# A change to a kernel

A Trainium2 kernel in raw Bass. Each change is traced through the code before it is run; then its result is given, and at the end why.

## The inputs

From the reference program:

~~~python
D_MODEL = 1024
BATCH = 1
SEQ = 512
DEPTH = 2
CHUNK = 64
N_A_LAYERS = DEPTH // 2
N_B_LAYERS = DEPTH - N_A_LAYERS
EPS = 1e-6
SGU_BLOCK = 128
SGU_WIDTH = 2 * D_MODEL
SGU_GROUPS = 8
SGU_GROUP_DIM = SGU_WIDTH // SGU_GROUPS
N_HEADS = 16
HEAD_DIM = D_MODEL // N_HEADS
Q_BLOCK = 128
N_GROUPS = 4
EXPERTS_PER_GROUP = 8
N_EXPERTS = N_GROUPS * EXPERTS_PER_GROUP
TOP_K = 2
D_EXPERT = D_MODEL // 2
EXPERT_BLOCK = 128
kernel_name = "yoco_gmlp_fox_hmoe_trunk"
_drawn_inputs = setup_inputs
def setup_inputs(seed: int = 0) -> dict:
    key = jax.random.key(seed)
    ks = jax.random.split(key, 32)
    def nrm(k, shape, scale):
        return jax.random.normal(k, shape, jnp.float32) * scale
    def gain(k, shape):
        return 1.0 + 0.02 * jax.random.normal(k, shape, jnp.float32)
    NA, NB, L = N_A_LAYERS, N_B_LAYERS, DEPTH
    return {
        "x": nrm(ks[0], (BATCH, SEQ, D_MODEL), 1.0),
        "a_norm": gain(ks[1], (NA, D_MODEL)),
        "a_w_in": nrm(ks[2], (NA, D_MODEL, 2 * SGU_WIDTH), D_MODEL ** -0.5),
        "a_b_in": nrm(ks[3], (NA, 2 * SGU_WIDTH), 0.01),
        "a_v_norm": gain(ks[4], (NA, SGU_WIDTH)),
        "a_w_s": nrm(ks[5], (NA, SGU_GROUPS, SGU_BLOCK, SGU_BLOCK), SGU_BLOCK ** -0.5),
        "a_b_s": gain(ks[6], (NA, SGU_GROUPS, SGU_BLOCK)),
        "a_w_out": nrm(ks[7], (NA, SGU_WIDTH, D_MODEL), SGU_WIDTH ** -0.5),
        "kv_norm": gain(ks[8], (D_MODEL,)),
        "kv_w": nrm(ks[9], (D_MODEL, 2 * D_MODEL + N_HEADS), D_MODEL ** -0.5),
        "kv_b_f": nrm(ks[10], (N_HEADS,), 0.01),
        "k_norm": gain(ks[11], (HEAD_DIM,)),
        "b_norm": gain(ks[12], (NB, D_MODEL)),
        "b_w_qg": nrm(ks[13], (NB, D_MODEL, 2 * D_MODEL), D_MODEL ** -0.5),
        "q_norm": gain(ks[14], (NB, HEAD_DIM)),
        "b_w_out": nrm(ks[15], (NB, D_MODEL, D_MODEL), D_MODEL ** -0.5),
        "m_norm": gain(ks[16], (L, D_MODEL)),
        "m_w_group": nrm(ks[17], (L, D_MODEL, N_GROUPS), D_MODEL ** -0.5),
        "m_b_group": nrm(ks[18], (L, N_GROUPS), 0.01),
        "m_w_expert": nrm(ks[19], (L, D_MODEL, N_EXPERTS), D_MODEL ** -0.5),
        "m_b_expert": nrm(ks[20], (L, N_EXPERTS), 0.01),
        "m_w1": nrm(ks[21], (L, N_EXPERTS, D_MODEL, D_EXPERT), D_MODEL ** -0.5),
        "m_w3": nrm(ks[22], (L, N_EXPERTS, D_MODEL, D_EXPERT), D_MODEL ** -0.5),
        "m_w2": nrm(ks[23], (L, N_EXPERTS, D_EXPERT, D_MODEL), D_EXPERT ** -0.5),
    }
def setup_inputs(seed=0):
    import zlib
    import numpy as np
    out = dict(_drawn_inputs(seed))
    spreads = {}
    factors = {'a_b_in': 2.969,
     'kv_norm': 3.213,
     'kv_b_f': 8.0,
     'k_norm': 8.0,
     'b_norm': 4.08,
     'q_norm': 5.244,
     'm_b_group': 3.181,
     'm_b_expert': 3.165}
    for name, (base, spread) in spreads.items():
        noise = np.random.default_rng([zlib.crc32(name.encode()), seed]).standard_normal(out[name].shape)
        drawn = base * np.exp(spread * noise) if base else spread * noise
        out[name] = __import__('jax').numpy.asarray(drawn.astype(out[name].dtype))
    for name, factor in factors.items():
        out[name] = (out[name] * factor).astype(out[name].dtype)
    return out
~~~

## The kernel

This version passes the check below. Parts that the changes do not touch are left out, as marked.

~~~python
from contextlib import ExitStack
import concourse.bass as bass
from concourse import mybir
F32 = mybir.dt.float32
I32 = mybir.dt.int32
BF16 = mybir.dt.bfloat16
F32R = mybir.dt.float32r
ALU = mybir.AluOpType
ACT = mybir.ActivationFunctionType
AX = mybir.AxisListType.X
P = 128
D = 1024
T = 512
NT = T // P
KD = D // P
# ... lines 16 to 19 left out
HEADS = 16
PAIRS = HEADS // 2
DH = D // HEADS
NG = 4
EPG = 8
NE = NG * EPG
DE = D // 2
KE = DE // P
NR = NG + NE
# ... lines 29 to 37 stand in the diff
          m_w1, m_w3, m_w2, out):
    with ExitStack() as ctx:
        def sb(name, shape, dt=F32):
            return ctx.enter_context(nc.sbuf_tensor(name, shape, dt))
        def sem(name):
# ... lines 43 to 49 stand in the diff
            full = sb(name, shape)
            return full, nc.alloc_sbuf_tensor_at(name + "_r", shape, F32R, offset=place)
        X = sb("X", [P, NT, D])
# ... lines 53 to 56 left out
        h_tok = H[:, :].rearrange("p (t k q) -> p t k q", t=NT, k=KD)
        hT = H[:, :].rearrange("p (k n) -> p k n", k=KD)
        TILE = KD * COL
        w1_sb = [EB[s][:, 0:TILE].rearrange("p (k n) -> p k n", k=KD) for s in range(NBUF)]
        w3_sb = [EB[s][:, TILE:2 * TILE].rearrange("p (k n) -> p k n", k=KD) for s in range(NBUF)]
        w2_sb = [EB[s][:, 2 * TILE:3 * TILE].rearrange("p (k n) -> p k n", k=KE) for s in range(NBUF)]
# ... lines 63 to 81 left out
        y_got = EB[2][:, 0:2 * TILE].rearrange("p (i n) -> p i n", i=2 * NT)
        PT = EB[0][:, 2 * TILE:3 * TILE].rearrange("p (h b n) -> p h b n", h=2, b=NT)
        def scr(a, b):
            return SCR[:, a:b]
        hrow = [scr(s * D, (s + 1) * D).rearrange("p (k q) -> p k q", k=KD) for s in range(2)]
        junk = scr(4 * D, 5 * D)
# ... lines 88 to 93 left out
        hTc = [scr(s * D, (s + 1) * D).rearrange("p (k q) -> p k q", k=KD) for s in range(2)]
        xg = scr(0, COL)
# ... lines 96 to 106 stand in the diff
            return scr(at[0] - n, at[0])
        lg = route(NT * NR).rearrange("p (t n) -> p t n", t=NT)
        el = route(NT * NE).rearrange("p (t n) -> p t n", t=NT)
        oh = [route(NT * NE).rearrange("p (t n) -> p t n", t=NT) for _ in range(2)]
        cand = route(NT * NE).rearrange("p (t n) -> p t n", t=NT)
        msum = route(NT * NE).rearrange("p (t n) -> p t n", t=NT)
# ... lines 113 to 131 stand in the diff
        rinv = sb("rinv", [P, NT])
        vss = sb("vss", [P, NT, 4])
# ... lines 134 to 138 left out
        eps = sb("eps", [P, 1])
# ... lines 140 to 142 left out
        wf = sb("wf", [P, KD, HEADS])
        bf_bc = sb("bf_bc", [P, HEADS])
        lf = sb("lf", [P, 3, NT * HEADS])
        wr = sb("wr", [P, KD, NR])
        br = sb("br", [P, NR])
        ident = sb("ident", [P, P])
        tri = sb("tri", [P, P])
        tri_in = sb("tri_in", [P, P])
        ones = sb("ones", [P, P])
# ... lines 152 to 154 left out
        iota_c = sb("iota_c", [P, CAP])
        thr7 = sb("thr7", [P, 8])
        ps = [ctx.enter_context(nc.psum_tensor(f"ps{i}", [P, COL], F32)) for i in range(8)]
# ... lines 158 to 163 stand in the diff
        tile_loaded = sems("tile_loaded", 2)
        w_hi = sem("w_hi")
        w_lo = sem("w_lo")
        h_lo = sem("h_lo")
        acc_ready = sem("acc_ready")
        dve_step = sem("dve_step")
        act_step = sem("act_step")
        norm = {}
        for n in ("a", "m0", "kv", "b", "m1"):
            norm[n] = {k: sem(f"{n}_{k}") for k in ("gain", "rms", "hrow", "tr", "ht")}
# ... lines 174 to 184 left out
        x_mixed = sem("x_mixed")
        route_exp_in = sem("route_exp_in")
        route_exp = sem("route_exp")
        moe = []
# ... lines 189 to 192 left out
            moe[l]["w13"] = sems(f"moe{l}_w13_", NBUF)
            moe[l]["w2"] = sems(f"moe{l}_w2_", NBUF)
            moe[l]["y_got"] = sems(f"moe{l}_y_got", NT)
# ... lines 196 to 222 left out
        x_attn = sem("x_attn")
# ... lines 224 to 234 left out
        T_V, T_U, T_O, T_K, T_VV, T_Q, T_G, T_WO = 0, 4, 8, 12, 14, 16, 18, 20
        G_V, G_U, G_K, G_VV, G_Q, G_WO = 0, 16, 32, 40, 48, 56
        def split_no(i):
            return i if i < T_G else i - (T_WO - T_G)
        H_LO = {"a": 0, "kv": 2 * NT, "b": 4 * NT}
        H_BACK = 6 * NT
# ... lines 241 to 246 stand in the diff
        @block.sync
        def _(sp):
            def load_tile(i):
                if i >= 2:
                    j = i - 2
                    if T_O <= j < T_K:
                        sp.wait_ge(out_done, 4 * (j - T_O + 1))
                    elif j >= T_G:
                        sp.wait_ge(g_done, 4 * (j - T_G + 1))
                    else:
# ... lines 257 to 299 stand in the diff
            sp.wait_ge(moe[0]["up"], ended)
            for i in range(T_K, T_K + 2):
                sp.dma_start(ring[i % 2], tiles[i]).then_inc(tile_loaded[i % 2], 16)
# ... lines 303 to 309 stand in the diff
                sp.wait_ge(moe[1]["combined"], 2 * t + 2)
                sp.dma_start(out[0, t * P:(t + 1) * P, :], X[:, t, :]).then_inc(stored, 16)
            sp.wait_ge(stored, 16 * NT)
        @block.gpsimd
        def _(pool):
            g = nc.gpsimd
            made = [0]
            def make(ins):
                made[0] += 1
                ins.then_inc(const_made, 1)
# ... lines 320 to 324 left out
            make(g.memset(mask_b[:, :], 0.0))
            make(g.memset(eps[:, :], EPS))
# ... lines 327 to 332 stand in the diff
            pool.wait_ge(const_made, made[0])
            for m in (ident, ident_b):
                g.affine_select(out=m[:, :], in_=m[:, :], compare_op=ALU.not_equal, fill=1.0, base=0,
                                pattern=[[-1, P]], channel_multiplier=1).then_inc(const_ready, 1)
            g.affine_select(out=tri[:, :], in_=tri[:, :], compare_op=ALU.is_ge, fill=0.0, base=-1,
                            pattern=[[1, P]], channel_multiplier=-1).then_inc(const_ready, 1)
            g.affine_select(out=tri_in[:, :], in_=tri_in[:, :], compare_op=ALU.is_ge, fill=0.0, base=0,
                            pattern=[[1, P]], channel_multiplier=-1).then_inc(const_ready, 1)
            g.affine_select(out=mask_b[:, :], in_=mask_b[:, :], compare_op=ALU.is_ge, fill=-BIG, base=0,
                            pattern=[[-1, P]], channel_multiplier=1).then_inc(const_ready, 1)
            def load_gain(n, src):
                pool.dma_start(gain[:, :], src.partition_broadcast(P)).then_inc(norm[n]["gain"], 16)
            def load_router(l):
                m = moe[l]
                pool.dma_start(wr[:, :, 0:NG], m_w_group[l].rearrange("(p k) n -> p k n", k=KD))\
                    .then_inc(m["router_loaded"], 16)
                pool.dma_start(wr[:, :, NG:NR], m_w_expert[l].rearrange("(p k) n -> p k n", k=KD))\
                    .then_inc(m["router_loaded"], 16)
                pool.dma_start(br[:, 0:NG], m_b_group[l].partition_broadcast(P)).then_inc(m["router_loaded"], 16)
                pool.dma_start(br[:, NG:NR], m_b_expert[l].partition_broadcast(P)).then_inc(m["router_loaded"], 16)
            def gather_outputs(l):
                m = moe[l]
                pool.wait_ge(m["y_complete"], 1)
# ... lines 356 to 362 stand in the diff
            pool.dma_start(spare[:, 2 * D:3 * D], a_b_s[0].rearrange("g t -> (g t)").partition_broadcast(P))\
                .then_inc(small_loaded, 16)
# ... lines 365 to 387 left out
            pool.wait_ge(norm["kv"]["hrow"], NT)
            load_gain("b", b_norm[0])
            pool.wait_ge(norm["b"]["hrow"], NT)
# ... lines 391 to 393 left out
        def _(act):
            a = nc.scalar
            done = [0]
            def then(ins):
# ... lines 398 to 409 stand in the diff
                        after_first()
                    for h in range(2):
                        act.wait_ge(norm[n]["tr"], 2 * t + h + 1)
                        a.activation(hT_hi[:, 4 * h:4 * h + 4, t * P:(t + 1) * P],
                                     turn_bank(n, t, h)[:, :].rearrange("p (k n) -> p k n", k=4), ACT.Copy)\
                            .then_inc(norm[n]["ht"], 1)
            def split_hi(j, loads, q0=0, q1=4):
                act.wait_ge(tile_loaded[j], 16 * loads)
                for q in range(q0, q1):
                    a.activation(ring_hi[j][:, 2 * q:2 * q + 2, :], ring[j][:, 2 * q:2 * q + 2, :], ACT.Copy)\
# ... lines 420 to 429 stand in the diff
                        act.wait_ge(norm[f"m{l}"]["tr"], 2 * t + h + 1)
# ... lines 431 to 456 stand in the diff
            stats("a", lambda t: (x_loaded[t], 16))
            transposed_rows("a", lambda: split_tile(0))
            with act.Fori(0, 2) as r:
                for j in range(2):
                    for t in range(NT):
# ... lines 462 to 465 left out
                        a.activation(junk[:, 0:COL], v_t, ACT.Square,
                                     accum_out=vss[:, t, bass.ds(r * 2 + j, 1)]).then_inc(vr_ready, 1)
# ... lines 468 to 471 left out
            a.activation(junk[:, 0:1], rms[:, 0:1], ACT.Copy).then_inc(vr_ready, 1)
            act.wait_ge(wst_ready, 2)
            for c in range(NC):
                g = G_U + c
                act.wait_ge(acc_ready, g + 1)
# ... lines 477 to 479 left out
                    .then_inc(u_ready, 1)
                if c % 4 == 1:
# ... lines 482 to 489 stand in the diff
                for j in range(8):
                    g, q = g0 + j, 8 * r + j
                    act.wait_ge(acc_ready, g + 1)
                    if q >= 2:
                        act.wait_ge(hss_ready, q - 1)
                    a.activation(sq[q % 2], ps[g % 2][:, :], ACT.Square).then_inc(sq_ready, 1)
# ... lines 496 to 558 left out
        def _(dve):
            v = nc.vector
            done = [0]
            def then(ins):
                done[0] += 1
                ins.then_inc(dve_step, 1)
                dve.wait_ge(dve_step, done[0])
            def scaled_rows(n, dst, stats=True, combine=None):
                m = norm[n]
                dve.wait_ge(m["gain"], 16)
                for t in range(NT):
                    if combine is not None:
                        combine(t)
                    if stats:
                        dve.wait_ge(m["rms"], t + 1)
                        then(v.reciprocal(rinv[:, t:t + 1], rms[:, t:t + 1]))
                    if dst is hrow and t >= 2:
                        dve.wait_ge(m["tr"], 2 * t - 2)
                    to = hrow[t % 2] if dst is hrow else h_tok[:, t]
                    v.scalar_tensor_tensor(to, X[:, t, :].rearrange("p (q k) -> p k q", k=KD), rinv[:, t:t + 1],
                                           gain[:, :].rearrange("p (q k) -> p k q", k=KD), ALU.mult, ALU.mult)\
                        .then_inc(m["hrow"], 1)
# ... lines 581 to 586 left out
            def split_lo(j, number, q0=0, q1=4):
                for q in range(q0, q1):
                    dve.wait_ge(w_hi, 4 * number + q + 1)
                    v.tensor_tensor(ring_lo[j][:, 2 * q:2 * q + 2, :], ring[j][:, 2 * q:2 * q + 2, :],
                                    ring_hi[j][:, 2 * q:2 * q + 2, :].bitcast(F32), ALU.subtract).then_inc(w_lo, 1)
            def split_tile(i, q0=0, q1=4):
                split_lo(i % 2, split_no(i), q0, q1)
# ... lines 594 to 597 left out
            def first_of_max(vals, top, n, onehot):
                then(v.tensor_reduce(top, vals, AX, ALU.max))
                then(v.tensor_tensor(cand[:, :, 0:n], vals, bc(top, n), ALU.is_equal))
                then(v.tensor_tensor(cand[:, :, 0:n], cand[:, :, 0:n], over_t(iota_m[:, 0:n], n), ALU.mult))
# ... lines 602 to 618 stand in the diff
                then(v.tensor_scalar(pen, pen, BIG, -BIG, ALU.mult, ALU.add))
                v.tensor_tensor(ohg, glog, bc(gmax, NG), ALU.subtract).then_inc(route_exp_in, 1)
# ... lines 621 to 626 left out
                v.tensor_tensor(dexp, m2, m1, ALU.subtract).then_inc(route_exp_in, 1)
                v.tensor_tensor(msum, oh[0], oh[1], ALU.add).then_inc(m["lists_in"], 1)
# ... lines 629 to 633 left out
                v.tensor_tensor(w12[:, 4:8], w12[:, 0:4], dexp, ALU.mult).then_inc(m["step"], 1)
                dve.wait_ge(m["step"], 1)
                dve.wait_ge(m["lists_out"], 1)
                then(v.tensor_copy(cn[0:NE, 0:1], ps[6][0:NE, 0:1]))
# ... lines 638 to 663 stand in the diff
                dve.wait_ge(m["gath"], 1)
                v.tensor_copy(xg, ps[1][:, :]).then_inc(m["xg"], 1)
# ... lines 666 to 669 left out
                with dve.Fori(0, total) as n:
                    dve.wait_ge(m["silu"], n + 1)
                    v.tensor_tensor(hid[0:CAP, :], silu[CAP:P, :], ps[0][CAP:P, :], ALU.mult).then_inc(m["hid"], 1)
# ... lines 673 to 680 left out
                    def link(ins, k):
                        ins.then_inc(m["step"], 1)
                        dve.wait_ge(m["step"], 2 * n + k + 1)
# ... lines 684 to 727 left out
            for c in range(NC):
# ... lines 729 to 736 left out
                    .then_inc(gated, 1)
                if c % 4 == 1 and c >= 4:
# ... lines 739 to 751 stand in the diff
            scaled_rows("kv", hrow, combine=lambda t: combine(0, t + 1) if t + 1 < NT else None)
            for t in range(NT):
# ... lines 754 to 794 left out
            for u in range(n_units + 3):
# ... lines 796 to 814 left out
                if 1 <= u <= n_units:
# ... lines 816 to 819 left out
                    for h in range(2):
                        v.tensor_scalar(Pr[:, q % 3, h, 0:w], Pr[:, q % 3, h, 0:w], rrec[:, q % 3, h:h + 1], 0.5,
                                        ALU.mult, ALU.mult).then_inc(p_ready, 1)
# ... lines 823 to 828 left out
                if u >= 3 and (u - 3) % NT == NT - 1:
                    c = (u - 3) // NT
                    dve.wait_ge(o_done, c + 1)
                    dve.wait_ge(g_out, c + 1)
# ... lines 833 to 845 stand in the diff
        @block.tensor
        def _(pe):
            mm = nc.tensor.matmul
# ... lines 849 to 868 left out
            def transpose_rows(n, t, rows):
                m = norm[n]
                pe.wait_ge(m["hrow"], t + 1)
                for h in range(2):
                    if t >= 1:
                        pe.wait_ge(m["ht"], 2 * (t - 1) + h + 1)
                    for j in range(4):
                        last = nc.tensor.transpose(ps[2 + h][:, j * P:(j + 1) * P], rows[:, 4 * h + j, :], ident[:, :])
                    last.then_inc(m["tr"], 1)
            def project(i, g0, bank_free):
                wait_split(i)
                for t in range(NT):
# ... lines 881 to 884 left out
                    last.then_inc(acc_ready, 1)
            def project_transposed(i, g0, bank_free):
                wait_split(i)
                for j in range(4):
                    g = g0 + j
                    bank_free(g)
                    for k in range(KD):
# ... lines 892 to 928 stand in the diff
                        for h in range(2):
                            last = mm(ps[1][h * CAP:(h + 1) * CAP, :], S[:, c, :],
# ... lines 931 to 937 left out
                def expert(s, loads, r0, r1):
                    with pe.Fori(r0, r1) as n:
# ... lines 940 to 948 left out
                        for k in range(KE):
                            last = nc.tensor.transpose(ps[2][:, k * P:(k + 1) * P], hid[:, k:DE:KE], ident[:, :])
                        last.then_inc(m["hidT_tr"], 1)
# ... lines 952 to 958 stand in the diff
                                          w2_sb[s][:, k, h * COL:(h + 1) * COL], start=k == 0, stop=k == KE - 1)
                        last.then_inc(m["down"], 1)
# ... lines 961 to 967 stand in the diff
                    for s in range(NBUF):
                        expert(slot(s), r + 1, *items_of(r * NBUF + s))
# ... lines 970 to 1005 left out
            for n in range(2):
                for c in range(2):
# ... lines 1008 to 1010 left out
                    for t in range(NT):
                        if n == 1 and c == 0:
                            pe.wait_ge(x_mixed, t + 1)
                        for k in range(KD):
                            kc = 8 * c + k
                            last = split_product(ps[4 + t][:, :], (vg_hi[:, t, kc * P:(kc + 1) * P],
# ... lines 1017 to 1022 stand in the diff
            def turn_heads(q):
# ... lines 1024 to 1052 left out
                pe.wait_ge(*((v_out, 7 + j) if j < 2 else (kn_ready, 8 + j - 1)))
            project_heads("kv", T_K, G_K, 0, free_k)
# ... lines 1055 to 1062 stand in the diff
            project(T_VV + 1, G_VV + 4, free_vv)
            pe.wait_ge(kn_out, 8)
# ... lines 1065 to 1128 left out
            for n in range(2):
                i = T_WO + n
                wait_split(i)
                for t in range(NT):
                    g = G_WO + 4 * n + t
                    if 4 * n + t >= 2:
                        pe.wait_ge(x_attn, 4 * n + t - 1)
                    for c in range(PAIRS):
                        last = split_product(ps[g % 2][:, :], (GT_hi[:, c, t * P:(t + 1) * P],
# ... lines 1138 to 1143 stand in the diff
        "m_b_expert", "m_w1", "m_w3", "m_w2"]
def kernel(**inputs):
# ... lines 1146 to 1158 left out
~~~

## The check

Each version is built for the chip and then run in the instruction-level simulator with its race detector on. The run must end, and the outputs must be finite and agree with the reference within bounds. A version can fail by a data race, a semaphore race, a deadlock, NaN or inf, wrong values, a read of memory that it has not written, or a refusal by the build. The simulator fills memory that was never written with NaN and refuses most reads of bytes that still belong to an earlier tile.

## Change 1, to the kernel above

~~~diff
--- before.py
+++ after.py
@@ -29,9 +29,11 @@
 CAP = 64
 SLOTS = 2 * T
 MAX_ITEMS = SLOTS // CAP + NE
-NBASE = MAX_ITEMS + 2
+N_BASE = MAX_ITEMS + 2
+Y_ROWS = MAX_ITEMS * CAP
 NBUF = 3
 COL = 512
+HALF = P // 2
 BIG = 1e30
 def trunk(nc, x_in, a_norm, a_w_in, a_b_in, a_v_norm, a_w_s, a_b_s, a_w_out, kv_norm, kv_w, kv_b_f, k_norm,
           b_norm, b_w_qg, q_norm, b_w_out, m_norm, m_w_group, m_b_group, m_w_expert, m_b_expert,
@@ -43,7 +45,7 @@
             return ctx.enter_context(nc.semaphore(name))
         def sems(name, n):
             return [sem(f"{name}{i}") for i in range(n)]
-        y_rows = [nc.dram_tensor(f"y_rows{l}", (SLOTS + CAP, D), F32, kind="Internal").ap() for l in range(2)]
+        y_rows = nc.dram_tensor("y_rows", (Y_ROWS, D), F32, kind="Internal").ap()
         ncum_rows = nc.dram_tensor("ncum_rows", (HEADS, T), F32, kind="Internal").ap()
         def sb_split(name, shape):
             place = -(-nc.sbuf_base // 32) * 32
@@ -96,11 +98,11 @@
         xT = scr(COL, 2 * COL).rearrange("p (k c) -> p k c", k=KD)
         hid = scr(2 * COL, 3 * COL)
         silu = scr(3 * COL, 4 * COL)
-        ysb = scr(4 * COL, 5 * COL)
-        eqs = scr(5 * COL, 6 * COL).rearrange("p (k c j) -> p k c j", k=2, c=NT)
-        hidT = scr(6 * COL, 6 * COL + 256).rearrange("p (k c) -> p k c", k=KE)
-        S = scr(6 * COL + 256, 7 * COL).rearrange("p (c j) -> p c j", c=NT)
-        at = [7 * COL]
+        eqs = scr(4 * COL, 5 * COL).rearrange("p (k c j) -> p k c j", k=2, c=NT)
+        hidT = scr(5 * COL, 5 * COL + 256).rearrange("p (k c) -> p k c", k=KE)
+        S = scr(5 * COL + 256, 6 * COL).rearrange("p (c j) -> p c j", c=NT)
+        ysb = scr(6 * COL, 10 * COL)
+        at = [6 * COL]
         def route(n):
             at[0] += n
             assert at[0] <= 5 * D
@@ -113,19 +115,16 @@
         ohg = route(NT * NG).rearrange("p (t n) -> p t n", t=NT)
         pen = route(NT * NG).rearrange("p (t n) -> p t n", t=NT)
         cntb = route(P)
-        item_tmp = route(3 * NBASE).rearrange("p (a n) -> p a n", a=3)
         cmp7 = route(8)
         col = sb("col", [P, 64])
         gmax, gmin, gsum, m1, m2, mmin, dexp = (col[:, 4 * i:4 * i + 4] for i in range(7))
         cn = col[:, 28:30]
-        s0n0 = col[:, 30:32]
         pb = col[:, 32:40]
         gw = col[:, 40:44]
         w12 = sb("w12", [P, 8])
         pos = sb("pos", [P, 8])
         pos_i = sb("pos_i", [P, 8], I32)
-        base_f = sb("base_f", [P, NBASE])
-        base_i = sb("base_i", [1, NBASE + 2], I32)
+        item_slot = sb("item_slot", [P, N_BASE])
         n0_i = sb("n0_i", [1, NE + 2], I32)
         ss = sb("ss", [P, NT])
         rms = sb("rms", [P, NT])
@@ -158,6 +157,7 @@
         const_made = sem("const_made")
         const_ready = sem("const_ready")
         x_loaded = sems("x_loaded", NT)
+        y_filled = sem("y_filled")
         small_loaded = sem("small_loaded")
         col_loaded = sem("col_loaded")
         bv_loaded = sems("bv_loaded", 2)
@@ -241,6 +241,7 @@
         TURN = {"a": 3, "kv": 3, "b": 2}
         def turn_bank(n, t, h):
             return ps[2 + 2 * (t % TURN[n]) + h]
+        logit_bank = [ps[0], ps[4]]
         def slot(e):
             return (e + 1) % NBUF
         block = ctx.enter_context(nc.Block())
@@ -257,43 +258,49 @@
                         groups = 4 * (j + 1 if j < T_O else j + 1 - (T_K - T_O))
                         sp.wait_ge(acc_ready, groups)
                 sp.dma_start(ring[i % 2], tiles[i]).then_inc(tile_loaded[i % 2], 16)
-            def load_expert(l, e, w1=True, rest=True):
+            def load_expert(l, e, parts=(1, 3, 2)):
                 m, s = moe[l], slot(e)
-                if w1:
-                    sp.dma_start(w1_sb[s], m_w1[l, e].rearrange("(p k) n -> p k n", k=KD)).then_inc(m["w13"][s], 16)
-                if rest:
-                    sp.dma_start(w3_sb[s], m_w3[l, e].rearrange("(p k) n -> p k n", k=KD)).then_inc(m["w13"][s], 16)
-                    sp.dma_start(w2_sb[s], m_w2[l, e].rearrange("(p k) n -> p k n", k=KE)).then_inc(m["w2"][s], 16)
-            def load_later_expert(l, e, s):
+                for part in parts:
+                    w, to = {1: (m_w1, w1_sb), 3: (m_w3, w3_sb), 2: (m_w2, w2_sb)}[part]
+                    loaded = m["w2"][s] if part == 2 else m["w13"][s]
+                    sp.dma_start(to[s], w[l, e].rearrange("(p k) n -> p k n", k=to[s].shape[1])).then_inc(loaded, 16)
+            def load_later_expert(l, e, s, before, loads_before):
                 m = moe[l]
+                sp.wait_ge(m["w13"][before], 32 * loads_before)
                 ended = sp.value_load(n0_i[0:1, bass.ds(e - (NBUF - 1), 1)], min_val=1, max_val=MAX_ITEMS)
                 sp.wait_ge(m["up"], ended)
                 w1e = m_w1[l][bass.ds(e, 1), :, :].rearrange("a (p k) n -> p (a k) n", k=KD)
                 w3e = m_w3[l][bass.ds(e, 1), :, :].rearrange("a (p k) n -> p (a k) n", k=KD)
                 w2e = m_w2[l][bass.ds(e, 1), :, :].rearrange("a (p k) n -> p (a k) n", k=KE)
                 sp.dma_start(w1_sb[s], w1e).then_inc(m["w13"][s], 16)
+                sp.wait_ge(m["w2"][before], 16 * loads_before)
                 sp.dma_start(w3_sb[s], w3e).then_inc(m["w13"][s], 16)
                 sp.wait_ge(m["down"], ended)
                 sp.dma_start(w2_sb[s], w2e).then_inc(m["w2"][s], 16)
             def moe_loads(l):
                 m = moe[l]
-                load_expert(l, 0, w1=False)
+                load_expert(l, 0, (3, 2))
                 load_expert(l, 1)
-                load_expert(l, 2)
+                load_expert(l, 2, (3,))
                 sp.wait_ge(m["tables"], 2)
                 with sp.Fori(1, NE // NBUF) as r:
                     for s in range(NBUF):
-                        load_later_expert(l, r * NBUF + s, slot(s))
+                        load_later_expert(l, r * NBUF + s, slot(s), slot(s - 1), r + (1 if s else 0))
                 for e in range(NE // NBUF * NBUF, NE):
-                    load_later_expert(l, e, slot(e))
+                    load_later_expert(l, e, slot(e), slot(e - 1), (e - 1) // NBUF + 1)
             for t in range(NT):
                 sp.dma_start(X[:, t, :], x_in[0, t * P:(t + 1) * P, :]).then_inc(x_loaded[t], 16)
             load_tile(0)
             load_tile(1)
             for i in range(2, T_K):
                 load_tile(i)
+                r = SLOTS + (i - 2) * T
+                if r < Y_ROWS:
+                    sp.dma_start(y_rows[r:r + T, :].rearrange("(p t) n -> p t n", t=NT), X[:, :, :])\
+                        .then_inc(y_filled, 16)
             sp.wait_ge(out_done, 12)
-            load_expert(0, 0, rest=False)
+            load_expert(0, 0, (1,))
+            load_expert(0, 2, (1, 2))
             sp.wait_ge(out_done, 16)
             moe_loads(0)
             ended = sp.value_load(n0_i[0:1, NE - 1:NE], min_val=1, max_val=MAX_ITEMS)
@@ -303,7 +310,8 @@
             for i in range(T_K + 2, len(tiles)):
                 load_tile(i)
             sp.wait_ge(acc_ready, G_WO + 4)
-            load_expert(1, 0, rest=False)
+            load_expert(1, 0, (1,))
+            load_expert(1, 2, (1, 2))
             sp.wait_ge(acc_ready, G_WO + 8)
             moe_loads(1)
             for t in range(NT):
@@ -327,6 +335,8 @@
             make(g.iota(iota_m[:, :], pattern=[[1, NE]], base=-64, channel_multiplier=0,
                         allow_small_or_imprecise_dtypes=True))
             make(g.iota(iota_c[:, :], pattern=[[1, CAP]], base=0, channel_multiplier=0,
+                        allow_small_or_imprecise_dtypes=True))
+            make(g.iota(item_slot[:, :], pattern=[[CAP, N_BASE]], base=0, channel_multiplier=0,
                         allow_small_or_imprecise_dtypes=True))
             make(g.iota(thr7[:, :], pattern=[[CAP, 8]], base=CAP, channel_multiplier=0,
                         allow_small_or_imprecise_dtypes=True))
@@ -356,7 +366,7 @@
                 for t in range(NT):
                     for k in range(2):
                         g.indirect_dma_start(
-                            out=y_got[:, 2 * t + k, :], out_offset=None, in_=y_rows[l][0:SLOTS, :],
+                            out=y_got[:, 2 * t + k, :], out_offset=None, in_=y_rows[:, :],
                             in_offset=bass.IndirectOffsetOnAxis(ap=pos_i[:, 4 * k + t:4 * k + t + 1], axis=0),
                         ).then_inc(m["y_got"][t], 16)
             pool.dma_start(ws_raw, a_w_s[0].rearrange("g t s -> t g s")).then_inc(small_loaded, 16)
@@ -398,12 +408,14 @@
                 done[0] += 1
                 ins.then_inc(act_step, 1)
                 act.wait_ge(act_step, done[0])
+            def block_stats(n, t, ready):
+                act.wait_ge(*ready(t))
+                then(a.activation(junk, X[:, t, :], ACT.Square, accum_out=ss[:, t:t + 1]))
+                a.activation(rms[:, t:t + 1], ss[:, t:t + 1], ACT.Sqrt, bias=eps[:, :], scale=1.0 / D)\
+                    .then_inc(norm[n]["rms"], 1)
             def stats(n, ready):
                 for t in range(NT):
-                    act.wait_ge(*ready(t))
-                    then(a.activation(junk, X[:, t, :], ACT.Square, accum_out=ss[:, t:t + 1]))
-                    a.activation(rms[:, t:t + 1], ss[:, t:t + 1], ACT.Sqrt, bias=eps[:, :], scale=1.0 / D)\
-                        .then_inc(norm[n]["rms"], 1)
+                    block_stats(n, t, ready)
             def transposed_rows(n, after_first=None):
                 for t in range(NT):
                     if t == 1 and after_first is not None:
@@ -420,10 +432,9 @@
                         .then_inc(w_hi, 1)
             def split_tile(i, q0=0, q1=4):
                 split_hi(i % 2, i // 2 + 1, q0, q1)
-            def moe_act(l, ready):
+            def moe_act(l, ready, before_end=None):
                 m = moe[l]
-                stats(f"m{l}", ready)
-                for t in range(NT):
+                def router_rows(t):
                     if t >= 2:
                         act.wait_ge(m["logits"], t - 1)
                     for h in range(2):
@@ -431,26 +442,43 @@
                         a.activation(hTc[t % 2][:, 4 * h:4 * h + 4, :],
                                      ps[2 + h][:, :].rearrange("p (k n) -> p k n", k=4), ACT.Copy)\
                             .then_inc(norm[f"m{l}"]["ht"], 1)
+                for t in range(NT):
+                    block_stats(f"m{l}", t, ready)
+                    if t >= 1:
+                        router_rows(t - 1)
+                router_rows(NT - 1)
                 act.wait_ge(route_exp_in, 2 * l + 1)
                 a.activation(ohg, ohg, ACT.Exp).then_inc(route_exp, 1)
                 act.wait_ge(route_exp_in, 2 * l + 2)
                 a.activation(dexp, dexp, ACT.Exp).then_inc(route_exp, 1)
-                act.wait_ge(m["tables"], 3)
+                act.wait_ge(m["tables"], 2)
                 total = act.value_load(n0_i[0:1, NE:NE + 1], min_val=1, max_val=MAX_ITEMS)
                 a.activation(junk[:, 0:1], eps[:, :], ACT.Copy).then_inc(m["y_out"], 1)
-                a.activation(junk[:, 1:2], eps[:, :], ACT.Copy).then_inc(m["y_stored"], 1)
-                with act.Fori(0, total) as n:
+                a.activation(junk[:, 1:2], eps[:, :], ACT.Copy).then_inc(m["y_stored"], 17)
+                def item_silu(n):
                     act.wait_ge(m["up"], n + 1)
                     a.activation(silu[CAP:P, :], ps[0][0:CAP, :], ACT.Silu).then_inc(m["silu"], 1)
-                    base = act.value_load(base_i[0:1, bass.ds(n, 1)], min_val=0, max_val=SLOTS)
+                def item_output(n):
                     act.wait_ge(m["down"], n + 1)
-                    act.wait_ge(m["y_stored"], 32 * n + 1)
-                    a.activation(ysb, ps[4][:, :], ACT.Copy).then_inc(m["y_out"], 1)
-                    act.wait_ge(m["y_out"], n + 2)
                     for h in range(2):
-                        act.dma_start(y_rows[l][bass.ds(base, CAP), h * COL:(h + 1) * COL],
-                                      ysb[h * CAP:(h + 1) * CAP, :]).then_inc(m["y_stored"], 16)
-                act.wait_ge(m["y_stored"], 32 * total + 1)
+                        a.activation(ysb[0:CAP, bass.ds((n & 1) * D + h * COL, COL)], ps[4][h * CAP:(h + 1) * CAP, :],
+                                     ACT.Copy).then_inc(m["y_out"], 1)
+                def store_before(n):
+                    act.wait_ge(m["y_stored"], 16 * n + 1)
+                    act.wait_ge(m["y_out"], 2 * n + 1)
+                    act.dma_start(y_rows[bass.ds(n * CAP - CAP, CAP), :], ysb[0:CAP, bass.ds(((n + 1) & 1) * D, D)])\
+                        .then_inc(m["y_stored"], 16)
+                act.wait_ge(y_filled, 16 * ((Y_ROWS - SLOTS) // T))
+                item_silu(0)
+                item_output(0)
+                with act.Fori(1, total) as n:
+                    item_silu(n)
+                    store_before(n)
+                    item_output(n)
+                store_before(total)
+                if before_end is not None:
+                    before_end()
+                act.wait_ge(m["y_stored"], 16 * total + 17)
                 a.activation(junk[:, 0:1], eps[:, :], ACT.Copy).then_inc(m["y_complete"], 1)
             act.dma_start(gain[:, :], a_norm[0].partition_broadcast(P)).then_inc(norm["a"]["gain"], 16)
             act.wait_ge(const_ready, 5)
@@ -482,8 +510,7 @@
                     split_tile(T_U + c // 4 + 1)
             for i in range(T_O + 1, T_K):
                 split_tile(i)
-            moe_act(0, lambda t: (x_mixed, 4 + t + 1))
-            split_tile(T_K)
+            moe_act(0, lambda t: (x_mixed, 4 + t + 1), before_end=lambda: split_tile(T_K))
             stats("kv", lambda t: (moe[0]["combined"], 2 * t + 2))
             transposed_rows("kv")
             def head_norms(r, g0, gain_col, dst, splits):
@@ -602,17 +629,16 @@
                 then(v.tensor_reduce(mmin, cand[:, :, 0:n], AX, ALU.min))
                 then(v.tensor_tensor(onehot, over_t(iota_m[:, 0:n], n), bc(mmin, n), ALU.is_equal))
             def select(n, m, k, link):
-                link(v.tensor_scalar(pb, pos[:, :], base_f[:, bass.ds(n, 1)], None, ALU.subtract), 1)
+                link(v.tensor_scalar(pb, pos[:, :], item_slot[:, bass.ds(n, 1)], None, ALU.subtract), 1)
                 link(v.tensor_tensor(eqs.rearrange("p k c j -> p (k c) j"),
                                      pb.unsqueeze(2).to_broadcast([P, 8, CAP]),
                                      iota_c[:, :].unsqueeze(1).to_broadcast([P, 8, CAP]), ALU.is_equal), 2)
                 v.tensor_tensor(S, eqs[:, 0], eqs[:, 1], ALU.add).then_inc(m["sel"], 1)
             def moe_dve(l):
                 m = moe[l]
-                scaled_rows(f"m{l}", h_tok)
                 dve.wait_ge(m["router_loaded"], 64)
                 dve.wait_ge(m["logits"], NT)
-                then(v.tensor_tensor(lg, ps[4][:, 0:NT * NR].rearrange("p (t n) -> p t n", t=NT),
+                then(v.tensor_tensor(lg, logit_bank[l][:, 0:NT * NR].rearrange("p (t n) -> p t n", t=NT),
                                      over_t(br[:, :], NR), ALU.add))
                 glog = lg[:, :, 0:NG]
                 first_of_max(glog, gmax, NG, pen)
@@ -638,26 +664,16 @@
                 then(v.tensor_tensor(cmp7[0:NE, 0:7], thr7[0:NE, 0:7], cn[0:NE, 0:1].to_broadcast([NE, 7]), ALU.is_lt))
                 then(v.tensor_reduce(cn[0:NE, 1:2], cmp7[0:NE, 0:7], AX, ALU.add))
                 then(v.tensor_scalar(cn[0:NE, 1:2], cn[0:NE, 1:2], 1.0, None, ALU.add))
-                v.tensor_scalar(cntb[0:NE, :], ones[0:NE, :], cn[0:NE, 0:1], None, ALU.mult).then_inc(m["lists_in"], 1)
+                v.tensor_scalar(cntb[0:NE, :], ones[0:NE, :], cn[0:NE, 1:2], float(CAP), ALU.mult, ALU.mult)\
+                    .then_inc(m["lists_in"], 1)
                 dve.wait_ge(m["lists_out"], 2)
-                then(v.tensor_copy(s0n0[0:NE, :], ps[6][0:NE, 4:6]))
-                it = item_tmp[0:NE]
-                then(v.tensor_scalar(it[:, 0, :], iota_c[0:NE, 0:NBASE], s0n0[0:NE, 1:2], None, ALU.subtract))
-                then(v.tensor_scalar(it[:, 1, :], it[:, 0, :], float(CAP), s0n0[0:NE, 0:1], ALU.mult, ALU.add))
-                then(v.tensor_scalar(it[:, 2, :], it[:, 0, :], cn[0:NE, 1:2], None, ALU.is_lt))
-                then(v.tensor_tensor(it[:, 1, :], it[:, 1, :], it[:, 2, :], ALU.mult))
-                then(v.tensor_scalar(it[:, 2, :], it[:, 0, :], 0.0, None, ALU.is_ge))
-                v.tensor_tensor(it[:, 1, :], it[:, 1, :], it[:, 2, :], ALU.mult).then_inc(m["lists_in"], 1)
+                v.tensor_copy(n0_i[0:1, 0:NE + 1], ps[6][0:1, 8:8 + NE + 1]).then_inc(m["tables"], 1)
                 for k in range(2):
                     then(v.tensor_tensor(cand, oh[k], ps[5][:, 0:NT * NE].rearrange("p (t n) -> p t n", t=NT),
                                          ALU.mult))
                     then(v.tensor_reduce(pos[:, 4 * k:4 * k + 4], cand, AX, ALU.add))
                 v.tensor_copy(pos_i[:, :], pos[:, :]).then_inc(m["tables"], 1)
-                v.tensor_copy(n0_i[0:1, 0:NE + 1], ps[6][0:1, 8:8 + NE + 1]).then_inc(m["tables"], 1)
-                dve.wait_ge(m["lists_out"], 3)
-                then(v.tensor_copy(base_f[:, :], ps[7][:, 0:NBASE]))
-                v.tensor_copy(base_i[0:1, 0:NBASE], base_f[0:1, :]).then_inc(m["tables"], 1)
-                dve.wait_ge(m["tables"], 3)
+                dve.wait_ge(m["tables"], 2)
                 total = dve.value_load(n0_i[0:1, NE:NE + 1], min_val=1, max_val=MAX_ITEMS)
                 v.memset(hid[CAP:P, :], 0.0)
                 select(0, m, 0, lambda ins, k: then(ins))
@@ -739,13 +755,17 @@
                     split_tile(T_U + c // 4 + 1)
             split_tile(T_O + 1)
             split_tile(T_O + 2)
-            for n in range(2):
-                if n == 1:
-                    split_tile(T_O + 3)
-                for t in range(NT):
+            def add_mixed(n, t):
+                if t < NT:
                     dve.wait_ge(out_done, 8 * n + 4 + t + 1)
                     v.tensor_tensor(X[:, t, n * COL:(n + 1) * COL], X[:, t, n * COL:(n + 1) * COL], ps[4 + t][:, :],
                                     ALU.add).then_inc(x_mixed, 1)
+            dve.wait_ge(y_filled, 16 * ((Y_ROWS - SLOTS) // T))
+            for t in range(NT):
+                add_mixed(0, t)
+            split_tile(T_O + 3)
+            add_mixed(1, 0)
+            scaled_rows("m0", h_tok, combine=lambda t: add_mixed(1, t + 1))
             moe_dve(0)
             split_tile(T_K)
             combine(0, 0)
@@ -833,13 +853,18 @@
                     then(v.scalar_tensor_tensor(QT[:, c, :], GT[:, c, :], 1.0, ps[6][:, :], ALU.add, ALU.mult))
                     then(v.tensor_copy(GT_hi[:, c, :], QT[:, c, :]))
                     v.tensor_tensor(GT_lo[:, c, :], QT[:, c, :], GT_hi[:, c, :].bitcast(F32), ALU.subtract).then_inc(o_gated, 1)
-            for j in range(8):
-                g, t, n = G_WO + j, j % NT, j // NT
-                dve.wait_ge(acc_ready, g + 1)
-                v.tensor_tensor(X[:, t, n * COL:(n + 1) * COL], X[:, t, n * COL:(n + 1) * COL], ps[g % 2][:, :],
-                                ALU.add).then_inc(x_attn, 1)
-                if j == 0:
-                    split_tile(T_WO + 1)
+            def add_attended(n, t):
+                if t < NT:
+                    g = G_WO + 4 * n + t
+                    dve.wait_ge(acc_ready, g + 1)
+                    v.tensor_tensor(X[:, t, n * COL:(n + 1) * COL], X[:, t, n * COL:(n + 1) * COL], ps[g % 2][:, :],
+                                    ALU.add).then_inc(x_attn, 1)
+            add_attended(0, 0)
+            split_tile(T_WO + 1)
+            for t in range(1, NT):
+                add_attended(0, t)
+            add_attended(1, 0)
+            scaled_rows("m1", h_tok, combine=lambda t: add_attended(1, t + 1))
             moe_dve(1)
             for t in range(NT):
                 combine(1, t)
@@ -892,37 +917,42 @@
                         last = split_product(ps[g % 2][:, :], w_part(i % 2, k, j * P, (j + 1) * P), h_part(k),
                                              k == 0, k == KD - 1)
                     last.then_inc(acc_ready, 1)
-            def moe_pe(l):
+            def router_step(l, t):
                 m = moe[l]
                 def logits(t):
                     pe.wait_ge(norm[f"m{l}"]["ht"], 2 * t + 2)
                     for k in range(KD):
-                        last = mm(ps[4][:, t * NR:(t + 1) * NR], hTc[t % 2][:, k, :], wr[:, k, :],
-                                  start=k == 0, stop=k == KD - 1)
+                        for h in range(2):
+                            last = mm(logit_bank[l][h * HALF:(h + 1) * HALF, t * NR:(t + 1) * NR],
+                                      hTc[t % 2][:, k, h * HALF:(h + 1) * HALF], wr[:, k, :],
+                                      start=k == 0, stop=k == KD - 1)
                     last.then_inc(m["logits"], 1)
-                pe.wait_ge(m["router_loaded"], 64)
-                for t in range(NT):
+                if t >= 1:
+                    if t == 1:
+                        pe.wait_ge(m["router_loaded"], 64)
+                    else:
+                        logits(t - 2)
+                    transpose_rows(f"m{l}", t - 1, h_tok[:, t - 1])
+                if t == NT - 1:
+                    logits(t - 1)
                     transpose_rows(f"m{l}", t, h_tok[:, t])
-                    if t >= 1:
-                        logits(t - 1)
-                logits(NT - 1)
+                    logits(t)
+            def moe_pe(l):
+                m = moe[l]
                 pe.wait_ge(m["lists_in"], 1)
                 for c in range(NT):
                     last = mm(ps[6][0:NE, 0:1], msum[:, c, :], ones[:, 0:1], start=c == 0, stop=c == NT - 1)
                 last.then_inc(m["lists_out"], 1)
+                ranks = ps[5][:, 0:NT * NE].rearrange("p (t n) -> p t n", t=NT)
+                mm(ranks, tri[:, :], msum, start=True, stop=False)
+                for b in range(NT - 1):
+                    later = NT - 1 - b
+                    mm(ranks[:, b + 1:NT, :], ones[:, :], msum[:, b, :].unsqueeze(1).to_broadcast([P, later, NE]),
+                       start=False, stop=False)
                 pe.wait_ge(m["lists_in"], 2)
-                mm(ps[6][0:NE, 4:6], tri[0:NE, 0:NE], cn[0:NE, :], start=True, stop=True)
                 mm(ps[6][0:1, 8:8 + NE + 1], cn[0:NE, 1:2], tri[0:NE, 0:NE + 1], start=True, stop=True)
-                for c in range(NT):
-                    rk = ps[5][:, c * NE:(c + 1) * NE]
-                    mm(rk, tri[:, :], msum[:, c, :], start=True, stop=False)
-                    for b in range(c):
-                        mm(rk, ones[:, :], msum[:, b, :], start=False, stop=False)
-                    last = mm(rk, cntb[0:NE, :], tri[0:NE, 0:NE], start=False, stop=True)
-                last.then_inc(m["lists_out"], 1)
-                pe.wait_ge(m["lists_in"], 3)
-                mm(ps[7][:, 0:NBASE], ones[0:NE, :], item_tmp[0:NE, 1, :], start=True, stop=True)\
-                    .then_inc(m["lists_out"], 1)
+                mm(ranks, cntb[0:NE, :], tri[0:NE, 0:NE].unsqueeze(1).to_broadcast([NE, NT, NE]),
+                   start=False, stop=True).then_inc(m["lists_out"], 1)
                 def gather(n):
                     pe.wait_ge(m["sel"], n + 1)
                     for c in range(NT):
@@ -952,7 +982,7 @@
                         transpose_item(n + 1)
                         pe.wait_ge(m["hidT"], n + 1)
                         pe.wait_ge(m["w2"][s], 16 * loads)
-                        pe.wait_ge(m["y_out"], n + 1)
+                        pe.wait_ge(m["y_out"], 2 * n + 1)
                         for k in range(KE):
                             for h in range(2):
                                 last = mm(ps[4][h * CAP:(h + 1) * CAP, :], hidT[:, k, :],
@@ -961,7 +991,7 @@
                 def items_of(e):
                     return (pe.value_load(n0_i[0:1, bass.ds(e, 1)], min_val=0, max_val=MAX_ITEMS - 1),
                             pe.value_load(n0_i[0:1, bass.ds(e + 1, 1)], min_val=1, max_val=MAX_ITEMS))
-                pe.wait_ge(m["tables"], 3)
+                pe.wait_ge(m["tables"], 2)
                 gather(0)
                 transpose_item(0)
                 with pe.Fori(0, NE // NBUF) as r:
@@ -1017,6 +1047,8 @@
                                                                    vg_lo[c][:, t, k * P:(k + 1) * P]),
                                                  w_part(i % 2, k), c == 0 and k == 0, c == 1 and k == KD - 1)
                         last.then_inc(out_done, 1)
+                        if n == 1 and c == 1:
+                            router_step(0, t)
             moe_pe(0)
             for t in range(NT):
                 transpose_dense_rows("kv", t)
@@ -1055,8 +1087,10 @@
             for t in range(NT):
                 for k in range(KD):
                     for part, h in enumerate(h_part(k, t)):
-                        last = mm(ps[6][:, t * HEADS:(t + 1) * HEADS], h.bitcast(F32), wf[:, k, :],
-                                  start=k == 0 and part == 0, stop=k == KD - 1 and part == 1)
+                        for c in range(2):
+                            last = mm(ps[6][c * HALF:(c + 1) * HALF, t * HEADS:(t + 1) * HEADS],
+                                      h.bitcast(F32)[:, c * HALF:(c + 1) * HALF], wf[:, k, :],
+                                      start=k == 0 and part == 0, stop=k == KD - 1 and part == 1)
             last.then_inc(f_done, 1)
             turn_heads(7)
             project(T_VV, G_VV, free_vv)
@@ -1138,6 +1172,8 @@
                                                                GT_lo[:, c, t * P:(t + 1) * P]),
                                              w_part(i % 2, c), c == 0, c == PAIRS - 1)
                     last.then_inc(acc_ready, 1)
+                    if n == 1:
+                        router_step(1, t)
             moe_pe(1)
 _INS = ["x", "a_norm", "a_w_in", "a_b_in", "a_v_norm", "a_w_s", "a_b_s", "a_w_out", "kv_norm", "kv_w", "kv_b_f",
         "k_norm", "b_norm", "b_w_qg", "q_norm", "b_w_out", "m_norm", "m_w_group", "m_b_group", "m_w_expert",
~~~

### Trace

**1. Hunks in order.**
- Constants: `N_BASE` 50, `Y_ROWS` 3072, `HALF` 64. One `y_rows` serves both layers.
- SCR: `eqs`, `hidT`, `S` move down. `ysb` becomes columns 3072..5120, and `route` starts at 3072.
- `item_slot` replaces `base_f`, `base_i` and `item_tmp`. New are `y_filled` and `logit_bank` = ps[0]/ps[4].
- SP: loads by `parts`, waits on the expert before, four fills of `y_rows`, earlier loads of expert 2.
- Pool: an added iota, and a gather over all of `y_rows`.
- ACT: stats interleaved with router rows, a double-buffered `ysb`, one store per item, `split_tile(T_K)` before `y_complete`.
- DVE: tables 3 to 2, lists 3 to 2, `add_mixed`/`add_attended` interleaved with `scaled_rows`.
- PE: `router_step` inside both output projections, broadcast rank matmuls, 64-column halves, `y_out` at 2n+1.

**2. Fills.** `MAX_ITEMS` = 16+32 = 48. For i=2,3,4,5, r = 1024, 1536, 2048, 2560; i=6 gives 3072 and stops. `y_filled` ends at 64, and the waits ask 16*(2048//512) = 64. Is X loaded when SP reads it? `load_tile(2)` first waits `acc_ready` 4. Four row groups need every `hrow`, hence `rms`, hence ACT's `x_loaded` waits. DVE waits 64 before its first X add, and ACT waits 64 before its first store. Both hazards close there.

**3. Unfilled rows 0..1023.** Each of 32 experts has at least one item (`cn` adds 1.0), so at least 32*64 = 2048 rows are stored. Rows beyond the stores are filled. The total is at most 48 items, so the last row is 3071. Layer 1's stores depend, through attention, on layer 0's combined rows, so the shared tensor is not overwritten early.

**4. Item tables.** `cntb` = items*64 per expert. With `tri[0:NE, 0:NE]` it adds the padded start of expert e. `mm(ranks, tri, msum, start=True)` sets all 128 columns; b=0 adds to blocks 1..3, b=1 to 2..3, b=2 to 3. Block c gets every b<c. `item_slot[n]` = 64n, so `pb` lies in 0..63 exactly for item n. The iota precedes `pool.wait_ge(const_made, made[0])` and is counted. The msum matmuls start at `lists_in` 1, which follows the `msum` write. ps[5] is distinct from ps[6], which DVE reads meanwhile. PE rewrites ps[6] only after `lists_in` 2, after that read.

**5. Scratch overlap.** Route length: 144+128+256+128+128+16+16+128+8 = 952, so 3072..4024, short of junk at 4096. `ysb` covers it. Are route tensors live at item 0? The last readers are PE's `cntb`/`msum` matmuls (before `lists_out` 2) and DVE's `oh`/`cand` ops (before `tables` 2). ACT waits `tables` 2. ACT's junk columns 0 and 1 fall in `ysb` slot 1, but `y_out` and `y_stored` waits separate them from item 1. The final junk write follows completion of all stores. `eqs` 2048..2560, `hidT` to 2816 and `S` to 3072 are disjoint.

**6. Stores.** `y_stored` starts at 17. n=1 waits 17 and stores item 0 from slot (2&1)=0. n=2 waits 33, meaning item 0 landed, then stores item 1 from slot 1, and item 2 overwrites slot 0. For general n, 17+16(n-1) = 16n+1, exact. With total=48 the last store covers rows 3008..3071 and the final wait is 785. Only one store is in flight, so completions are not mixed. `y_out` starts at 1 and gains 2 per item; PE and the store both wait 2n+1, meaning item n-1 is copied. The increment of 17 on an activation departs from the Trainium skill's overview, which states compute semaphores increment by 1; the old mixed count already added DMA increments to one. No printed check refuses 17, nor `n & 1` as an index expression.

**7. Does the interleaving deadlock?** Layer 0, n=1, c=1:
- t=1: `out_done` is 14. DVE `add_mixed(1,1)` passes and makes row 0; PE transposes it.
- t=2: `logits(0)` needs ACT `router_rows(0)`, after `block_stats(1)`, `x_mixed` 6, already produced. Row 1 needs `out_done` 15, present.
- t=3: `logits(1)` needs `x_mixed` 7; row 2 needs `out_done` 16. Then logits(2), row 3, logits(3), with ACT's `logits` waits 1 and 2 met in turn.

Layer 1 has the same shape: `add_attended(1,1)` needs `acc_ready` G_WO+6, incremented before `router_step(1,1)`. The projection's `x_attn` waits trail by two groups. No cycle.

**8. Banks.** In layer 0 the outputs use ps[4..7], the transposes ps[2..3], logits ps[0]. In layer 1 outputs use ps[0..1], logits ps[4]. The halves write partitions 0..63 and 64..127. The Trainium skill's PSUM page makes `first_mm` clear a bank only in the written quadrants, so the two open groups do not erase each other. The `wf` halves in ps[6] behave alike.

**9. Weight loads.** e=3 waits on slot(-1)=0, one load (expert 2). e=4 waits slot 1, two loads (0 and 3). e=30 waits slot 0 ten times (2..29). e=31 waits slot 1 eleven times (0..30). Expert 2 still has w1 and w3 for 32 and w2 for 16. These waits concern already issued DMAs.

**10. Earlier writes to H and EB.** DVE writes `h_tok` while PE finishes the projection, and SP fills w1_sb[0] and w2_sb[0] at `out_done` 12 or `acc_ready` G_WO+4. Do vg_lo, vg_hi, GT_lo or the ring share those bytes? The deciding definitions are left out. Printed: `PT` is w2_sb[0]'s tile, whose attention use precedes the T_WO products. No printed line shows an overlap with a live operand, so no race is established.

**11. Early split.** `split_tile(T_K)` on ACT follows the last `item_output`, so all ups and downs are finished. It touches only ring data, and its order among `w_hi` increments is unchanged. DVE's own split still follows.

**12. Weighing.** No certain fault appears. The riskiest new access is the early `h_tok`/expert-2 write beside the running projection, whose aliases are unseen. The `ysb` reuse closes at `act.wait_ge(m["y_stored"], 16 * n + 1)`. The forecast is a pass, held down by those unseen aliases.

Verdict before the run: it passes the check (chance of passing: 75 in 100).

### Result

The version passed the check.

## Why change 1 passed

A near version failed with a semaphore race:

~~~text
SemaphoreRace: SP (I-140) waits for semaphore $182 moe0_w13_1 >= 48, which can be met by SP (I-128) (incremented it to 48) and also by SP (I-132) (incremented it to 64): on hardware the wait may pass after either.
~~~

From that version to this one (the hunks that bear on the fault; 10 others are left out):

~~~diff
--- before.py
+++ after.py
@@ -258,13 +259,13 @@
                         sp.wait_ge(acc_ready, groups)
                 sp.dma_start(ring[i % 2], tiles[i]).then_inc(tile_loaded[i % 2], 16)
-            def load_expert(l, e, w1=True, rest=True):
+            def load_expert(l, e, parts=(1, 3, 2)):
                 m, s = moe[l], slot(e)
-                if w1:
-                    sp.dma_start(w1_sb[s], m_w1[l, e].rearrange("(p k) n -> p k n", k=KD)).then_inc(m["w13"][s], 16)
-                if rest:
-                    sp.dma_start(w3_sb[s], m_w3[l, e].rearrange("(p k) n -> p k n", k=KD)).then_inc(m["w13"][s], 16)
-                    sp.dma_start(w2_sb[s], m_w2[l, e].rearrange("(p k) n -> p k n", k=KE)).then_inc(m["w2"][s], 16)
-            def load_later_expert(l, e, s, loads, before, loads_before):
+                for part in parts:
+                    w, to = {1: (m_w1, w1_sb), 3: (m_w3, w3_sb), 2: (m_w2, w2_sb)}[part]
+                    loaded = m["w2"][s] if part == 2 else m["w13"][s]
+                    sp.dma_start(to[s], w[l, e].rearrange("(p k) n -> p k n", k=to[s].shape[1])).then_inc(loaded, 16)
+            def load_later_expert(l, e, s, before, loads_before):
                 m = moe[l]
+                sp.wait_ge(m["w13"][before], 32 * loads_before)
                 ended = sp.value_load(n0_i[0:1, bass.ds(e - (NBUF - 1), 1)], min_val=1, max_val=MAX_ITEMS)
                 sp.wait_ge(m["up"], ended)
@@ -272,22 +273,20 @@
                 w3e = m_w3[l][bass.ds(e, 1), :, :].rearrange("a (p k) n -> p (a k) n", k=KD)
                 w2e = m_w2[l][bass.ds(e, 1), :, :].rearrange("a (p k) n -> p (a k) n", k=KE)
-                sp.wait_ge(m["w13"][before], 32 * loads_before)
                 sp.dma_start(w1_sb[s], w1e).then_inc(m["w13"][s], 16)
                 sp.wait_ge(m["w2"][before], 16 * loads_before)
                 sp.dma_start(w3_sb[s], w3e).then_inc(m["w13"][s], 16)
-                sp.wait_ge(m["w13"][s], 32 * loads - 16)
                 sp.wait_ge(m["down"], ended)
                 sp.dma_start(w2_sb[s], w2e).then_inc(m["w2"][s], 16)
             def moe_loads(l):
                 m = moe[l]
-                load_expert(l, 0, w1=False)
+                load_expert(l, 0, (3, 2))
                 load_expert(l, 1)
-                load_expert(l, 2)
+                load_expert(l, 2, (3,))
                 sp.wait_ge(m["tables"], 2)
                 with sp.Fori(1, NE // NBUF) as r:
                     for s in range(NBUF):
-                        load_later_expert(l, r * NBUF + s, slot(s), r + 1, slot(s - 1), r + (1 if s else 0))
+                        load_later_expert(l, r * NBUF + s, slot(s), slot(s - 1), r + (1 if s else 0))
                 for e in range(NE // NBUF * NBUF, NE):
-                    load_later_expert(l, e, slot(e), e // NBUF + 1, slot(e - 1), (e - 1) // NBUF + 1)
+                    load_later_expert(l, e, slot(e), slot(e - 1), (e - 1) // NBUF + 1)
             for t in range(NT):
                 sp.dma_start(X[:, t, :], x_in[0, t * P:(t + 1) * P, :]).then_inc(x_loaded[t], 16)
@@ -301,5 +300,6 @@
                         .then_inc(y_filled, 16)
             sp.wait_ge(out_done, 12)
-            load_expert(0, 0, rest=False)
+            load_expert(0, 0, (1,))
+            load_expert(0, 2, (1, 2))
             sp.wait_ge(out_done, 16)
             moe_loads(0)
@@ -311,5 +311,6 @@
                 load_tile(i)
             sp.wait_ge(acc_ready, G_WO + 4)
-            load_expert(1, 0, rest=False)
+            load_expert(1, 0, (1,))
+            load_expert(1, 2, (1, 2))
             sp.wait_ge(acc_ready, G_WO + 8)
             moe_loads(1)
~~~

The easiest place to break is the weight prefetch: each `w13` semaphore takes two DMAs of 16 per expert, w1 and w3. A wait on such a semaphore that asks for less than the full count issued so far is safe when each increment it leaves out is ordered after those it counts.

The near version had `sp.wait_ge(m["w13"][s], 32 * loads - 16)` after both DMAs of expert 3. With `loads` 2 that asks for 48 of `moe0_w13_1`. The message says I-128 brought it to 48 and I-132 to 64. These are likely the w1 and w3 DMAs. Either can meet the wait, so it cannot prove that w1 landed. That rule comes from the message. The Trainium skill's DMA page agrees: with two DMAs in flight on one semaphore, the later one's engine increments can fill the earlier one's count.

This version drops that wait. It keeps the pacing on the expert before, which the near version had too, and moves its `w13` wait ahead of the `value_load`. `sp.wait_ge(m["w13"][before], 32 * loads_before)` asks 32 of slot 0 for e=3 and 64 of slot 1 for e=4. For e=30 it asks 320 of slot 0, for e=31 352 of slot 1. Each is everything issued there. Expert 2's w1 now goes out well before its w3, with `sp.wait_ge(out_done, 16)` or `sp.wait_ge(acc_ready, G_WO + 8)` between them, yet no SP wait on their own semaphore stands between them, and the total is still 32. `y_stored` has one store in flight, kept so by `act.wait_ge(m["y_stored"], 16 * n + 1)`.

On a chip. No chip run of this version is shown, and a pass in the simulator leaves that open.

The trace in hindsight. The forecast was right. Step 9 decided the risky place: its counts 1, 2, 10 and 11 recount correctly. Its reason, "These waits concern already issued DMAs", is too thin, since the near version's failing wait also concerned issued DMAs. What matters is that 32 per load is the full count. Step 6 gave that reason for `y_stored`; 33, 785 and rows 3008..3071 hold.



Step 10 rested on left-out alias definitions. The pass settles that the simulator found no race there. It also settles that the increment of 17 and `n & 1`, doubts of step 6, are accepted by the build and the simulator.

To carry over. When a change adds or moves waits on a semaphore that two DMAs increment, check that each wait asks for the full count of all DMAs issued on it by then, or that each increment it leaves out is ordered after those it counts; the count after the first of a pair in flight meets neither.
